# A change to a kernel

A Trainium2 kernel in raw Bass. Each change is traced through the code before it is run; then its result is given, and at the end why.

## The inputs

From the reference program:

~~~python
D_MODEL = 1024
BATCH = 1
SEQ = 256
DEPTH = 2
D_MIX = D_MODEL
CONV_DIM = D_MIX // 2
CONV_GROUPS = 8
CONV_WIDTH = 31
GLA_HEADS = 4
GLA_VAL_DIM = D_MIX // 2
GLA_HEAD_V = GLA_VAL_DIM // GLA_HEADS
GLA_KEY_DIM = GLA_VAL_DIM // 2
GLA_HEAD_K = GLA_KEY_DIM // GLA_HEADS
GATE_RANK = 16
GATE_TAU = 16.0
GLA_CHUNK = 64
IN_COLS = 2 * CONV_DIM + 2 * GLA_KEY_DIM + 2 * GLA_VAL_DIM + GATE_RANK
MEM_LEN = 256
X_HEADS = 4
X_HEAD_DIM = D_MODEL // X_HEADS
D_FF = int(math.ceil(8 * D_MODEL / 3 / 256) * 256)
DEEPNORM_ALPHA = (2 * DEPTH) ** 0.25
DEEPNORM_BETA = (8 * DEPTH) ** -0.25
LN_EPS = 1e-5
GRID_W = 64
CTX_LEN = 256
N_MIXERS = 2
N_MLA_LAYERS = (DEPTH + N_MIXERS - 1) // N_MIXERS
N_POOL_LAYERS = DEPTH // N_MIXERS
MLA_HEADS = 8
QK_NOPE_DIM = 128
QK_ROPE_DIM = 64
V_HEAD_DIM = 128
Q_LORA_RANK = 384
KV_LORA_RANK = 256
MLA_IN_DIM = Q_LORA_RANK + KV_LORA_RANK + QK_ROPE_DIM
ROPE_THETA = 10000.0
Q_BLOCK = 128
POOL_WINDOWS = (2, 4, 8, 16)
N_POOL_GROUPS = 4
def setup_inputs(seed=0):
    out = dict(first_inputs(seed))
    for name, value in second_inputs(seed + 1).items():
        if name != "x":
            out[name + "_2"] = value
    return out
def setup_inputs(seed=0):
    import zlib
    import numpy as np
    out = dict(_drawn_inputs(seed))
    spreads = {}
    factors = {'b_a': 8.0,
     'conv_b': 4.563,
     'conv_ln_g': 6.587,
     'conv_ln_b': 7.6,
     'gla_norm_g': 7.462,
     'ctx_2': 6.357,
     'c_ctx_2': 3.205,
     'b_mod_2': 3.349,
     'mla_q_norm_2': 8.0,
     'mla_kv_norm_2': 8.0,
     'mla_w_uq_2': 4.354,
     'pool_scale_2': 4.647}
    for name, (base, spread) in spreads.items():
        noise = np.random.default_rng([zlib.crc32(name.encode()), seed]).standard_normal(out[name].shape)
        drawn = base * np.exp(spread * noise) if base else spread * noise
        out[name] = __import__('jax').numpy.asarray(drawn.astype(out[name].dtype))
    for name, factor in factors.items():
        out[name] = (out[name] * factor).astype(out[name].dtype)
    return out
~~~

## The kernel

This version passes the check below. Parts that the changes do not touch are left out, as marked.

~~~python
# ... lines 1 to 3 stand in the diff
from concourse import mybir
F32 = mybir.dt.float32
U32 = mybir.dt.uint32
ALU = mybir.AluOpType
ACT = mybir.ActivationFunctionType
AX_X = mybir.AxisListType.X
P = 128
D = 1024
KD = D // P
T = 256
TT = T // P
DEPTH = 2
# ... lines 16 to 19 left out
GH, GK, GV, CHUNK = 4, 64, 128, 64
GF = GH * GK // P
NCHUNK = T // CHUNK
RANK = 16
XH = 4
FF = 2816
KF = FF // P
MH, NOPE, ROPE, VD = 8, 128, 64, 128
QL, KVL = 384, 256
GROUPS, WINDOWS = 4, (2, 4, 8, 16)
PH, NK, TOPK = 8, 128, 16
NEXP = NK * NK
PANEL = KD * 4 * P
SLOTS = 4
AHEAD = 2
NBANK = 4
NEG = -3.0e38
A_PANELS = [("glu", 0), ("glu", 1), ("qk", 0), ("v", 0), ("r", 0), ("xk", 0), ("xv", 0), ("xv", 1),
            ("mix", 0), ("mix", 1), ("xk", 1), ("xq", 0), ("mod", 0), ("xq", 1), ("xo", 0), ("xo", 1)]
# ... lines 39 to 42 left out
B_PANELS = ([("zi", 0), ("zi", 1), ("uq", 0), ("uq", 1), ("ukv", 0), ("wo", 0), ("wo", 1)]
            + [("pq", 0), ("pk", 0), ("pq", 1), ("pq", 2), ("pq", 3)])
C_PANELS = ([("pin", 0), ("pin", 1), ("grp", 0), ("pout", 0), ("pout", 1)]
            + [("pq", 0), ("pk", 0), ("pq", 1), ("pq", 2), ("pq", 3)])
NPANELS = DEPTH * len(A_PANELS) + len(B_PANELS) + len(C_PANELS)
A_TILES = ([("glu", i) for i in range(8)] + [("qk", i) for i in range(4)] + [("v", i) for i in range(2)]
           + [("r", i) for i in range(4)] + [("xk", i) for i in range(4)] + [("upd", i) for i in range(3)]
           + [("xv", i) for i in range(2)] + [("o", i) for i in range(4)] + [("xv", i) for i in range(2, 4)]
           + [("mix", i) for i in range(8)] + [("xk", 4), ("xk", 5)] + [("xq", i) for i in range(8)]
# ... lines 52 to 66 stand in the diff
def columns(widths):
    at, out = 0, {}
# ... lines 69 to 75 left out
VEC_B, NVEC_B = columns([("ln0_g", 8), ("ln0_b", 8), ("ln_g", 32), ("ln_b", 32),
                         ("q_norm", 3), ("kv_norm", 2), ("pool_scale", 8)])
CONST, NCONST = columns([("ident", P), ("cos", 2 * T), ("sin", 2 * T), ("scan", T), ("iota", TOPK),
# ... lines 79 to 81 left out
A_MEM, A_END = columns(LN_W + [
# ... lines 83 to 97 left out
C_MEM, C_END = columns(LN_W + [("zp", KD * (T + 16)), ("s1", 2 * (T + 16)), ("s2", 2 * (T + 16)),
# ... lines 99 to 104 stand in the diff
    ("ring", HOME * 2 * D), ("s12", TT * 2 * PH * NK), ("wk", 2 * NK),
    ("v16", 2 * TOPK), ("i16", 2 * TOPK), ("if", 2 * TOPK), ("cand", T), ("cw", T), ("top", TOPK), ("pos", TOPK),
    ("ab", 2 * TOPK), ("abf", 2 * TOPK), ("oh", T), ("sel", 2 * TOPK), ("idf", TOPK), ("idx", 2 * TOPK),
    ("gate", 2 * TOPK), ("gs", 4), ("dot", 2 * TOPK), ("act", 2 * TOPK), ("wt", 2 * TOPK),
# ... lines 109 to 114 stand in the diff
        assert len(self.order) == len(tiles)
    def at(self, stage, i):
        n = self.order[(stage, i)]
        return n % NBANK, n // NBANK
def build_program(nc, panels, vec_a, vec_b, consts, mask_in, acts, tables, c_rows, out):
    with ExitStack() as ctx:
        def sb(name, cols, dt=F32):
            return ctx.enter_context(nc.sbuf_tensor(name, [P, cols], dt))
        sems = {}
        def sem(name):
            if name not in sems:
                sems[name] = ctx.enter_context(nc.semaphore(name))
            return sems[name]
        ring = sb("weight_ring", SLOTS * PANEL)
        xT = sb("xT", KD * T)
# ... lines 130 to 134 left out
        vb = sb("vb", NVEC_B)
# ... lines 136 to 140 left out
        T_ = [ctx.enter_context(nc.psum_tensor(f"tile{b}", [P, 512], F32)) for b in range(NBANK)]
        M = [ctx.enter_context(nc.psum_tensor(f"misc{b}", [P, 512], F32)) for b in range(4)]
        def cut(mem, name, pat=None, **kw):
            ap = arena[:, mem[name]]
            return ap.rearrange(pat, **kw) if pat else ap
        x3 = xT[:, :].rearrange("p (f t) -> p f t", f=KD)
        mem3 = memT[:, :].rearrange("p (f t) -> p f t", f=KD)
        cond = cut(A_MEM, "cs", "p (c n) -> p c n", c=2)
        ident = cst[:, CONST["ident"]]
        mod4 = modT[:, :].rearrange("p (l j c) -> p l j c", l=DEPTH, c=2)
        xc = cut(A_MEM, "xc", "p (f t) -> p f t", f=KD)
        sq = cut(A_MEM, "sq", "p (f t) -> p f t", f=KD)
        sd, rstd = cut(A_MEM, "sd"), cut(A_MEM, "rstd")
# ... lines 154 to 171 stand in the diff
                if use:
                    self.pe.wait_ge(sem(f"bank_read{b}"), use)
                return T_[b]
            def filled(self, ins, stage, i):
                ins.then_inc(sem(f"bank_filled{self.tiles.at(stage, i)[0]}"), 1)
            def feature_tiles(self, w, stage, first, count, K, rhs, N, ready=None):
                for j in range(count):
                    bank = self.bank(stage, first + j)
                    for k in range(K):
                        c = (j * K + k) * P
                        if ready and j == 0:
                            ready(k)
                        ins = nc.tensor.matmul(bank[:, 0:N], w[:, c:c + P], rhs[:, k, 0:N],
                                               start=(k == 0), stop=(k == K - 1))
                    self.filled(ins, stage, first + j)
# ... lines 187 to 199 left out
        def norm_pe(pe, ln, wait_written, src, n, between=None):
            stat_pe(wait_written, f"{ln}_sum", src, n, M[0][:, 0:T])
            if between:
                between()
            stat_pe(lambda f: pe.wait_ge(sem(f"{ln}_sq"), f + 1), f"{ln}_var", sq, n, M[3][:, T:2 * T])
# ... lines 205 to 217 left out
        def norm_act(act, ln, n, dst, tensor, table, g, b, off=0, func=ACT.Identity, between=None):
# ... lines 219 to 224 left out
            nc.scalar.activation(sd, M[3][:, T:2 * T], ACT.Sqrt, scale=1.0 / (n * P), bias=eps[:, 0:1]
                                 ).then_inc(sem(f"{ln}_sd"), 1)
            for f in range(n):
                act.wait_ge(sem(f"{ln}_scaled"), f + 1)
                nc.scalar.activation(dst[:, f, :], xc[:, f, :], func, scale=vcol(tensor, table, g, off + f),
                                     bias=vcol(tensor, table, b, off + f)).then_inc(sem(f"{ln}_out"), 1)
        class Reader:
            def __init__(self, eng, tiles):
                self.eng, self.tiles = eng, Ring(tiles)
            def full(self, stage, i):
                b, use = self.tiles.at(stage, i)
                self.eng.wait_ge(sem(f"bank_filled{b}"), use + 1)
                return T_[b]
            def free(self, ins, stage, i):
                ins.then_inc(sem(f"bank_read{self.tiles.at(stage, i)[0]}"), 1)
# ... lines 240 to 246 stand in the diff
                    sp.wait_ge(sem("mod_summed"), i + 1)
                else:
                    rd.full(*LAST_TILE.get((stage, i), (stage, 4 * i + 3)))
# ... lines 250 to 256 stand in the diff
                if beside and j == SLOTS - 1:
                    beside()
            if following:
                for j in range(AHEAD):
                    wait_used(*panel_list[max(i for i in range(n) if i % SLOTS == j)])
                    load(n + j, j, "next_landed")
                sp.wait_ge(sem("next_landed"), 16 * AHEAD)
        def first_panels(sp, base):
            for j in range(AHEAD):
                sp.dma_start(ring[:, j * PANEL:(j + 1) * PANEL], panels[base + j]).then_inc(sem("next_landed"), 16)
            sp.wait_ge(sem("next_landed"), 16 * AHEAD)
        def clear_semaphores():
            names = [name for name in sems if not name.startswith("row_landed")]
# ... lines 270 to 274 left out
                def _(sp):
                    clear(sp, 0)
                @block.gpsimd
                def _(pool):
                    clear(pool, 1)
                @block.vector
                def _(dve):
                    clear(dve, 2)
                @block.scalar
                def _(act):
                    clear(act, 3)
        with nc.Block() as block:
            @block.sync
            def _(sp):
                sp.dma_start(xT[:, :], acts[0]).then_inc(sem("x_landed"), 16)
                sp.dma_start(vb[:, :], vec_b).then_inc(sem("vec_landed"), 16)
                first_panels(sp, 0)
            @block.gpsimd
            def _(pool):
                nc.gpsimd.memset(ones[:, :], 1.0).then_inc(sem("ones_set"), 1)
                nc.gpsimd.memset(eps[:, 0:1], LN_EPS).then_inc(sem("eps_set"), 1)
                nc.gpsimd.memset(eps[:, 1:2], RMS_EPS).then_inc(sem("eps_set"), 1)
                nc.gpsimd.memset(small[:, 48:144], 0.0)
            @block.tensor
            def _(pe):
                pe.wait_ge(sem("ones_set"), 1)
                pe.wait_ge(sem("x_landed"), 16)
                for f in range(KD):
                    ins = nc.tensor.matmul(M[0][:, 0:T], ones[:, :], x3[:, f, :], start=(f == 0), stop=(f == KD - 1))
                ins.then_inc(sem("ln1_sum"), 1)
                stat_pe(lambda f: pe.wait_ge(sem("ln1_sq"), f + 1), "ln1_var", sq, KD, M[3][:, T:2 * T])
            @block.vector
            def _(dve):
                dve.wait_ge(sem("x_landed"), 16)
                norm_dve(dve, "ln1", x3, KD)
            @block.scalar
            def _(act):
                act.wait_ge(sem("vec_landed"), 16)
                act.wait_ge(sem("eps_set"), 2)
                norm_act(act, "ln1", KD, x3, vb, VEC_B, "ln0_g", "ln0_b")
# ... lines 315 to 342 left out
        with nc.Fori(0, DEPTH) as layer:
            with nc.Block() as block:
                @block.sync
                def _(sp):
                    sp.dma_start(va[:, :], vec_a[bass.ds(layer, 1)].rearrange("a p c -> (a p) c")
                                 ).then_inc(sem("vec_landed"), 16)
                    sp.dma_start(cst[:, :], consts).then_inc(sem("const_landed"), 16)
                    sp.dma_start(mask[:, :], mask_in).then_inc(sem("const_landed"), 16)
                    def memory_and_conditions():
                        sp.dma_start(memT[:, :], acts[1]).then_inc(sem("mem_landed"), 16)
                        sp.dma_start(cut(A_MEM, "cs"), c_rows).then_inc(sem("c_landed"), 16)
                    stream(sp, A_PANELS, A_TILES, layer * len(A_PANELS), True, memory_and_conditions)
# ... lines 355 to 620 left out
                    dve.wait_ge(sem("gate"), 1)
                    nc.vector.tensor_tensor(flat["z"], flat["z"], flat["za"], ALU.subtract).then_inc(sem("gate"), 1)
                    dve.wait_ge(sem("gate"), 2)
# ... lines 624 to 676 left out
                                                       op0=ALU.mult, op1=ALU.mult).then_inc(sem("gated"), 1)
# ... lines 678 to 736 left out
            clear_semaphores()
        lng, lnb = VEC_B["ln_g"].start, VEC_B["ln_b"].start
        POST = {"g": slice(lng, lng + 32), "b": slice(lnb, lnb + 32)}
        ht = memT[:, :].rearrange("p (a n) -> p a n", a=TT)
        hp = cut(Q_MEM, "hp", "p (f t) -> p f t", f=KD)
        pq = cut(Q_MEM, "pq", "p (j t) -> p j t", j=16)
        s12 = cut(P_MEM, "s12", "p (a n) -> p a n", a=TT)
        def mod_part(l, part, f, c=0):
# ... lines 745 to 753 stand in the diff
        i16 = cut(P_MEM, "i16").bitcast(U32).rearrange("p (b k) -> p b k", b=2)
# ... lines 755 to 764 left out
        idx = cut(P_MEM, "idx").bitcast(U32).rearrange("p (h k) -> p h k", h=2)
        gate = cut(P_MEM, "gate", "p (h k) -> p h k", h=2)
        gs = cut(P_MEM, "gs")
        dot, gelu, weight = cut(P_MEM, "dot"), cut(P_MEM, "act"), cut(P_MEM, "wt")
        diag = cut(P_MEM, "diag", "p (s n) -> p s n", s=NDIAG)
        iota = cst[:, CONST["iota"]]
        class Chain:
            def __init__(self, dve):
                self.dve, self.done = dve, 0
# ... lines 774 to 783 left out
        def select(chain, part, n, l):
# ... lines 785 to 790 left out
            if part == 3:
                chain.best16(top, pos, cand.rearrange("p i j -> p (i j)"), cw)
                nc.vector.tensor_scalar(gs[:, 0:1], top[:, 0:1], -1.0, None, ALU.mult).then_inc(sem("top_made"), 1)
# ... lines 794 to 804 left out
            if part == 5:
                chain(nc.vector.scalar_tensor_tensor(out=idf, in0=selected[:, 0, :], scalar=float(NK),
                                                     in1=selected[:, 1, :], op0=ALU.mult, op1=ALU.add))
# ... lines 808 to 830 stand in the diff
                    rd.read_wait("pq", 4 * g + j)
                bank = e.bank("ps", i)
                for j in range(4):
                    n = 4 * g + j
# ... lines 835 to 884 stand in the diff
                ins = nc.scalar.activation(gated[:, f, :], rd.full(stage, f)[:, 0:T], ACT.Copy,
                                           scale=mod_part(l, part, f))
                rd.free(ins, stage, f)
        def gated_residual_dve(dve, wait, signal):
            for f in range(KD):
                wait(f)
# ... lines 891 to 896 stand in the diff
        kr = cut(B_MEM, "kr", "p (f t) -> p f t", f=2)
# ... lines 898 to 911 left out
        with nc.Block() as block:
            @block.sync
            def _(sp):
                sp.dma_start(hh[:, :, T:2 * T], acts[2].rearrange("p (f t) -> p f t", f=KD)
                             ).then_inc(sem("ctx_landed"), 16)
                stream(sp, B_PANELS, B_TILES, DEPTH * len(A_PANELS), False)
# ... lines 918 to 923 stand in the diff
                e.feature_tiles(w[:, 3 * KD * P:], "zi", 3, 1, KD, hh, 2 * T,
# ... lines 925 to 981 left out
                for i in range(2):
# ... lines 983 to 989 stand in the diff
                act.wait_ge(sem("mod_ready"), 1)
                act.wait_ge(sem("ctx_landed"), 16)
                for f in range(KD):
                    nc.scalar.activation(hh[:, f, T:2 * T], hh[:, f, T:2 * T], ACT.Identity,
                                         scale=mod_part(0, 1, f, 1), bias=mod_part(0, 0, f, 1)
                                         ).then_inc(sem("hc_made"), 1)
                for i in range(3):
                    bank = rd.full("zi", i)
                    nc.scalar.activation(sq[:, i, :], bank[:, 0:T], ACT.Square).then_inc(sem("lsq_made"), 1)
# ... lines 999 to 1027 left out
                for h in range(MH):
                    softmax(h)
                    for a in range(TT):
                        n = 2 * h + a
                        if h:
                            rd.full("ox", h - 1)
# ... lines 1034 to 1040 stand in the diff
                scales = modT[:, :].rearrange("p (l q j) -> p l q j", l=DEPTH, q=6)
                for part in (1, 4):
                    ins = nc.vector.tensor_scalar(scales[:, :, part, :], scales[:, :, part, :], 1.0, None, ALU.add)
                    ins.then_inc(sem("mod_half" if part == 1 else "mod_ready"), 1)
# ... lines 1045 to 1048 left out
                def rotate(out1, out2, x1, x2, c, s, signal):
# ... lines 1050 to 1053 left out
                    for o_, a_, b_, op in ((out1, c, s, ALU.subtract), (out2, s, c, ALU.add)):
                        nc.vector.tensor_tensor(t1, x1, a_, ALU.mult).then_inc(sem("turned"), 1)
# ... lines 1056 to 1097 left out
                for h in range(MH):
# ... lines 1099 to 1106 left out
                    if h:
                        rd.free(nc.vector.tensor_copy(oxb[:, h - 1, :], rd.full("ox", h - 1)[:, 0:T]), "ox", h - 1)
# ... lines 1109 to 1223 stand in the diff
        zp = cut(C_MEM, "zp", "p (f t) -> p f t", f=KD)
# ... lines 1225 to 1227 left out
        invcnt = cst[:, CONST["invcnt"]].rearrange("p (g t) -> p g t", g=GROUPS)
# ... lines 1229 to 1244 stand in the diff
                    e.feature_tiles(e.panel("pin", i), "pin", 4 * i, 4, KD, hc3, T, None if i else modulated)
# ... lines 1246 to 1253 left out
                    e.filled(ins, "grp", j)
# ... lines 1255 to 1265 stand in the diff
                for f in range(KD):
                    rd.free(nc.scalar.activation(zp[:, f, PAD:PAD + T], rd.full("pin", f)[:, 0:T], ACT.Copy), "pin", f)
                for f in range(KD):
# ... lines 1269 to 1280 stand in the diff
                    rd.full("pin", f)
                steps = 0
                for g, w in enumerate(WINDOWS):
                    for f in (2 * g, 2 * g + 1):
                        rd.read_wait("pin", f)
# ... lines 1286 to 1294 left out
                    at = PAD - w // 2
# ... lines 1296 to 1300 left out
                    nc.vector.tensor_tensor(hc3[:, 2 * g:2 * g + 2, :], dst[:, :, 0:T],
# ... lines 1302 to 1313 stand in the diff
def by_partition(v):
# ... lines 1315 to 1330 left out
        c_a, c_g, q, k, v, r, _ = (w[:, cuts[i]:cuts[i + 1]] for i in range(7))
# ... lines 1332 to 1349 left out
    half = ROPE // 2
# ... lines 1351 to 1356 left out
    def peer(l):
        k12 = np.stack([a["peer_k1_2"][l], a["peer_k2_2"][l]], axis=1)
        return {"pq": four(a["peer_w_q_2"][l]), "pk": lambda i: pad(k12.transpose(3, 0, 1, 2).reshape(P, -1))}
# ... lines 1360 to 1367 left out
    grp = a["pool_w_grp_2"][0]
    made = {
        "pin": four(a["pool_w_in_2"][0]), "pout": four(a["pool_w_out_2"][0]),
        "grp": lambda i: pad(np.concatenate([feature_panel(grp[j // 2], [tile(j % 2)])[:, :2 * P] for j in range(8)],
                                            axis=1)), **peer(1)}
# ... lines 1373 to 1415 left out
~~~

## The check

Each version is built for the chip and then run in the instruction-level simulator with its race detector on. The run must end, and the outputs must be finite and agree with the reference within bounds. A version can fail by a data race, a semaphore race, a deadlock, NaN or inf, wrong values, a read of memory that it has not written, or a refusal by the build. The simulator fills memory that was never written with NaN and refuses most reads of bytes that still belong to an earlier tile.

## Change 1, to the kernel above

~~~diff
--- before.py
+++ after.py
@@ -1,3 +1,4 @@
+from collections import deque
 from contextlib import ExitStack
 import numpy as np
 import concourse.bass as bass
@@ -52,15 +53,17 @@
            + [("xk", 6), ("xk", 7)] + [("sc", i) for i in range(8)]
            + [("pt", i) for i in range(4)] + [("ox", i) for i in range(8)] + [("xo", i) for i in range(8)]
            + [("fi", i) for i in range(44)] + [("fo", i) for i in range(8)])
-PEER_TILES = ([("pq", i) for i in range(4)] + [("ps", 0)] + [("pq", i) for i in range(4, 16)]
-              + [("ht", i) for i in range(4)] + [("ps", i) for i in range(1, 8)])
+PEER_TILES = ([("pq", i) for i in range(4)] + [("ps", 0), ("ht", 0), ("ht", 1)]
+              + [("pq", i) for i in range(4, 8)] + [("ps", 1)] + [("pq", i) for i in range(8, 13)] + [("ps", 2)]
+              + [("pq", i) for i in range(13, 16)] + [("ps", 3), ("ht", 2), ("ht", 3)]
+              + [("ps", i) for i in range(4, 8)])
 B_TILES = ([("zi", i) for i in range(7)] + [("uq", i) for i in range(12)] + [("kn", i) for i in range(8)]
            + [("vm", i) for i in range(8)]
            + [t for h in range(MH) for t in [("sc", 2 * h), ("sc", 2 * h + 1)]
               + ([("pt", 2 * h - 2), ("pt", 2 * h - 1), ("ox", h - 1)] if h else [])]
            + [("pt", 14), ("pt", 15), ("ox", 7)] + [("wo", i) for i in range(8)] + PEER_TILES)
-C_TILES = ([("pin", i) for i in range(8)] + [("grp", i) for i in range(8)] + [("pout", i) for i in range(8)]
-           + PEER_TILES)
+C_TILES = ([("out", i) for i in range(4)] + [("pin", i) for i in range(8)] + [("grp", i) for i in range(8)] + [("pout", i) for i in range(8)]
+           + PEER_TILES + [("end", i) for i in range(4)])
 LAST_TILE = {("v", 0): ("v", 1), ("xv", 0): ("xv", 1), ("xv", 1): ("xv", 3), ("zi", 1): ("zi", 6), ("uq", 0): ("uq", 5),
              ("uq", 1): ("uq", 11), ("ukv", 0): ("vm", 7), ("grp", 0): ("grp", 7), ("pk", 0): ("ps", 7),
              **{("fo", i): ("fo", i) for i in range(8)}}
@@ -99,6 +102,8 @@
                                ("pooled", KD * T), ("yg", KD * T)])
 RING = 16
 HOME = 8
+HEADS = TT * PH
+JOINS = {"pq1": 0, "pq2": 48, "pq3": 80, "pk": 112}
 NDIAG = 4
 PAIR = 2
 P_MEM, P_END = columns([
@@ -109,6 +114,29 @@
     ("diag", NDIAG * P)])
 Q_MEM, Q_END = columns([("pad", P_END), ("hp", KD * T), ("pq", 16 * T)])
 assert max(A_END, X_END, F_END, B_END, C_END, P_END, Q_END) <= ARENA
+class Buffers:
+    def __init__(self, panel_list):
+        at = {"pk": panel_list.index(("pk", 0)), **{f"pq{i}": panel_list.index(("pq", i)) for i in range(1, 4)}}
+        queue = deque(("near", i) for i in range(HOME))
+        last, uses = {}, {}
+        self.place, self.use, self.after, self.panel = [], [], [], []
+        for s in range(HEADS * TOPK):
+            for name, first in JOINS.items():
+                if s == first:
+                    for half in range(2):
+                        place = ("far", 2 * (at[name] % SLOTS) + half)
+                        queue.append(place)
+                        last[place] = name
+            place = queue.popleft()
+            queue.append(place)
+            held = last.get(place)
+            self.place.append(place)
+            self.after.append(held if isinstance(held, int) else None)
+            self.panel.append(held if isinstance(held, str) else None)
+            uses[place] = uses.get(place, 0) + 1
+            self.use.append(uses[place])
+            last[place] = s
+        self.total = uses
 class Ring:
     def __init__(self, tiles):
         self.order = {t: n for n, t in enumerate(tiles)}
@@ -154,18 +182,18 @@
         def vcol(tensor, table, name, i=0):
             c = table[name].start + i
             return tensor[:, c:c + 1]
-        def panels_landed(n):
-            return 16 * (n // SLOTS + (n % SLOTS >= AHEAD))
+        def panels_landed(n, ahead=AHEAD):
+            return 16 * (n // SLOTS + (n % SLOTS >= ahead))
         class PE:
-            def __init__(self, pe, panel_list, tiles):
-                self.pe, self.list, self.n, self.tiles = pe, panel_list, 0, Ring(tiles)
+            def __init__(self, pe, panel_list, tiles, ahead=AHEAD):
+                self.pe, self.list, self.n, self.tiles, self.ahead = pe, panel_list, 0, Ring(tiles), ahead
             def panel(self, stage, i):
                 while self.list[self.n][0] == "mod":
                     self.n += 1
                 assert self.list[self.n] == (stage, i), (self.list[self.n], stage, i)
                 n, self.n = self.n, self.n + 1
-                if n >= AHEAD:
-                    self.pe.wait_ge(sem(f"panel_landed{n % SLOTS}"), panels_landed(n))
+                if n >= self.ahead:
+                    self.pe.wait_ge(sem(f"panel_landed{n % SLOTS}"), panels_landed(n, self.ahead))
                 return ring[:, (n % SLOTS) * PANEL:(n % SLOTS + 1) * PANEL]
             def bank(self, stage, i):
                 b, use = self.tiles.at(stage, i)
@@ -240,7 +268,7 @@
             def read_wait(self, stage, i):
                 b, use = self.tiles.at(stage, i)
                 self.eng.wait_ge(sem(f"bank_read{b}"), use + 1)
-        def stream(sp, panel_list, tiles, base, following, beside=None):
+        def stream(sp, panel_list, tiles, base, following, beside=None, ahead=AHEAD):
             rd, n = Reader(sp, tiles), len(panel_list)
             def wait_used(stage, i):
                 if stage == "mod":
@@ -250,7 +278,7 @@
             def load(j, slot, landed):
                 sp.dma_start(ring[:, slot * PANEL:(slot + 1) * PANEL],
                              panels[bass.ds(base + j, 1)].rearrange("a p c -> (a p) c")).then_inc(sem(landed), 16)
-            for j in range(AHEAD, n):
+            for j in range(ahead, n):
                 if j >= SLOTS:
                     wait_used(*panel_list[j - SLOTS])
                 load(j, j % SLOTS, f"panel_landed{j % SLOTS}")
@@ -745,9 +773,12 @@
             return mod4[:, l, part * KD + f, c:c + 1]
         near = cut(P_MEM, "ring", "p (s n) -> p s n", s=HOME)
         far = ring[:, :].rearrange("p (s n) -> p s n", s=RING - HOME)
-        def slot(s):
-            s %= RING
-            return near[:, s, :] if s < HOME else far[:, s - HOME, :]
+        def slot(rows, s):
+            kind, i = rows.place[s]
+            return (near if kind == "near" else far)[:, i, :]
+        def landing(rows, s):
+            kind, i = rows.place[s]
+            return sem(f"row_landed{i if kind == 'near' else HOME + i}")
         scores = cut(P_MEM, "s12", "p (n b k) -> p n b k", n=TT * PH, b=2)
         wk = cut(P_MEM, "wk", "p (b n) -> p b n", b=2)
         v16 = cut(P_MEM, "v16", "p (b k) -> p b k", b=2)
@@ -808,23 +839,24 @@
                 nc.vector.tensor_scalar(idx[:, n % 2, :], idf, float(l * NEXP), None, ALU.add
                                         ).then_inc(sem("idx_made"), 1)
             if part == 6:
-                chain.dve.wait_ge(sem("gate_exp"), max(n, 1))
+                chain.dve.wait_ge(sem("gate_exp"), n + 1)
                 chain(nc.vector.reciprocal(gs[:, 2:3], gs[:, 1:2]))
                 nc.vector.tensor_scalar(gate[:, n % 2, :], gate[:, n % 2, :], gs[:, 2:3], None, ALU.mult
                                         ).then_inc(sem("gate_made"), 1)
         def gate_exp(act, n):
-            act.wait_ge(sem("top_made"), max(n, 1))
+            act.wait_ge(sem("top_made"), n + 1)
             nc.scalar.activation(gate[:, n % 2, :], top, ACT.Exp, bias=gs[:, 0:1], accum_out=gs[:, 1:2]
                                  ).then_inc(sem("gate_exp"), 1)
-        def gather(pool, s):
-            n, k = s // TOPK, s % TOPK
-            pool.indirect_dma_start(slot(s), None, tables,
-                                    bass.IndirectOffsetOnAxis(idx[:, n % 2, k:k + 1], 0)
-                                    ).then_inc(sem(f"row_landed{s % RING}"), 16)
-        def peer_prep_pe(e, rd):
-            def queries(i):
-                e.feature_tiles(e.panel("pq", i), "pq", 4 * i, 4, KD, hp, T,
-                                None if i else lambda k: e.pe.wait_ge(sem("hp_made"), k + 1))
+        def peer_pe(e, rd):
+            pe = e.pe
+            def query(w, i, k, ready=None):
+                bank = e.bank("pq", i) if k == 0 else T_[e.tiles.at("pq", i)[0]]
+                c = ((i % 4) * KD + k) * P
+                if ready:
+                    ready(k)
+                ins = nc.tensor.matmul(bank[:, 0:T], w[:, c:c + P], hp[:, k, :], start=(k == 0), stop=(k == KD - 1))
+                if k == KD - 1:
+                    e.filled(ins, "pq", i)
             def key_scores(i):
                 a, g = i // 4, i % 4
                 for j in range(4):
@@ -835,50 +867,154 @@
                     ins = nc.tensor.matmul(bank[:, j * P:(j + 1) * P], pq[:, n, a * P:(a + 1) * P],
                                            keys[:, n * P:(n + 1) * P], start=True, stop=True)
                 e.filled(ins, "ps", i)
-            queries(0)
+            def turned_rows(i, j):
+                bank = e.bank("ht", i) if j == 0 else T_[e.tiles.at("ht", i)[0]]
+                f = (i % 2) * 4 + j
+                ins = nc.tensor.transpose(bank[:, j * P:(j + 1) * P], hp[:, f, (i // 2) * P:(i // 2 + 1) * P], ident)
+                if j == 3:
+                    e.filled(ins, "ht", i)
+            w = e.panel("pq", 0)
+            for i in range(4):
+                for k in range(KD):
+                    query(w, i, k, None if i else lambda k: pe.wait_ge(sem("hp_made"), k + 1))
             keys = e.panel("pk", 0)
             key_scores(0)
-            for i in range(1, 4):
-                queries(i)
-            for i in range(4):
-                bank = e.bank("ht", i)
+            for i in range(2):
                 for j in range(4):
-                    f = (i % 2) * 4 + j
-                    ins = nc.tensor.transpose(bank[:, j * P:(j + 1) * P], hp[:, f, (i // 2) * P:(i // 2 + 1) * P],
-                                              ident)
-                e.filled(ins, "ht", i)
-            for i in range(1, 8):
-                key_scores(i)
-        def peer_prep_act(act, rd):
-            for i in range(16):
+                    turned_rows(i, j)
+            w = e.panel("pq", 1)
+            for i in range(4, 8):
+                for k in range(KD):
+                    query(w, i, k)
+            key_scores(1)
+            def beside(s):
+                nonlocal w
+                if s in (0, 32):
+                    w = e.panel("pq", 2 + s // 32)
+                if s == 40:
+                    key_scores(2)
+                if s < 64:
+                    query(w, 8 + s // KD, s % KD)
+                if s == 68:
+                    key_scores(3)
+                if 72 <= s < 80:
+                    turned_rows(2 + (s - 72) // 4, s % 4)
+                if s in (84, 88, 92, 96):
+                    key_scores(4 + (s - 84) // 4)
+            for s in range(HEADS * TOPK):
+                a, first, last = s // (PH * TOPK), s % (PH * TOPK) == 0, (s + 1) % (PH * TOPK) == 0
+                pe.wait_ge(sem("diag_made"), s + 1)
+                for b in range(2):
+                    ins = nc.tensor.matmul(M[2 * a + b][:, :], diag[:, s % NDIAG, :],
+                                           slot(e.rows, s)[:, D + b * 512:D + (b + 1) * 512],
+                                           start=first, stop=last)
+                ins.then_inc(sem("row_used"), 1)
+                beside(s)
+        def peer_act(act, rd):
+            def query(i):
                 ins = nc.scalar.activation(pq[:, i, :], rd.full("pq", i)[:, 0:T], ACT.Copy)
                 rd.free(ins, "pq", i)
+            def key_scores(i):
+                ins = nc.scalar.activation(s12[:, i // 4, (i % 4) * 512:(i % 4 + 1) * 512], rd.full("ps", i)[:, :],
+                                           ACT.Copy)
+                rd.free(ins, "ps", i)
+            def turned_rows(i):
+                ins = nc.scalar.activation(ht[:, i // 2, (i % 2) * 512:(i % 2 + 1) * 512], rd.full("ht", i)[:, :],
+                                           ACT.Copy)
+                rd.free(ins, "ht", i)
+            for i in range(4):
+                query(i)
+            key_scores(0)
+            for i in range(2):
+                turned_rows(i)
+            for i in range(4, 8):
+                query(i)
+            key_scores(1)
             gate_exp(act, 0)
+            def beside(s0):
+                if s0 % KD == 2 and 10 <= s0 <= 66:
+                    query(8 + (s0 - 10) // KD)
+                if s0 == 42:
+                    key_scores(2)
+                if s0 == 70:
+                    key_scores(3)
+                if s0 in (78, 82):
+                    turned_rows(2 + (s0 - 78) // 4)
+                if s0 in (86, 90, 94, 98):
+                    key_scores(4 + (s0 - 86) // 4)
+            for s0 in range(0, HEADS * TOPK, PAIR):
+                n, c = s0 // TOPK, s0 % (2 * TOPK)
+                act.wait_ge(sem("dot_made"), s0 + PAIR)
+                nc.scalar.activation(gelu[:, c:c + PAIR], dot[:, c:c + PAIR], ACT.Gelu
+                                     ).then_inc(sem("gelu_made"), 1)
+                if s0 % TOPK == 0:
+                    act.wait_ge(sem("gate_made"), n + 1)
+                act.wait_ge(sem("gelu_made"), s0 // PAIR + 1)
+                for s in range(s0, s0 + PAIR):
+                    k, c = s % TOPK, s % (2 * TOPK)
+                    nc.scalar.activation(weight[:, c:c + 1], gelu[:, c:c + 1], ACT.Copy,
+                                         scale=gate[:, n % 2, k:k + 1]).then_inc(sem("weight_made"), 1)
+                for s in range(s0, s0 + PAIR):
+                    c = s % (2 * TOPK)
+                    act.wait_ge(sem("weight_made"), s + 1)
+                    if s >= NDIAG:
+                        act.wait_ge(sem("row_used"), s - NDIAG + 1)
+                    nc.scalar.activation(diag[:, s % NDIAG, :], ident, ACT.Copy, scale=weight[:, c:c + 1]
+                                         ).then_inc(sem("diag_made"), 1)
+                if s0 % TOPK // PAIR == 4 and n + 1 < HEADS:
+                    gate_exp(act, n + 1)
+                beside(s0)
         def modulated_dve(dst, l, part, signal, f):
             nc.vector.tensor_scalar(dst, x3[:, f, :], mod_part(l, part + 1, f), mod_part(l, part, f),
                                     ALU.mult, ALU.add).then_inc(sem(signal), 1)
-        def peer_prep_dve(dve, rd, l, ln):
+        def peer_dve(dve, rd, l, ln, rows):
             for f in range(KD):
                 dve.wait_ge(sem(f"{ln}_out"), f + 1)
                 modulated_dve(hp[:, f, :], l, 3, "hp_made", f)
-            def key_scores(i):
-                ins = nc.vector.tensor_copy(s12[:, i // 4, (i % 4) * 512:(i % 4 + 1) * 512], rd.full("ps", i)[:, :])
-                rd.free(ins, "ps", i)
             chain = Chain(dve)
-            key_scores(0)
             rd.read_wait("ps", 0)
             for part in range(6):
                 select(chain, part, 0, l)
-            for i in range(4):
-                ins = nc.vector.tensor_copy(ht[:, i // 2, (i % 2) * 512:(i % 2 + 1) * 512], rd.full("ht", i)[:, :])
-                rd.free(ins, "ht", i)
-            for i in range(1, 8):
-                key_scores(i)
-            select(chain, 6, 0, l)
-        def peer_prep_pool(pool):
-            pool.wait_ge(sem("idx_made"), 1)
-            for s in range(HOME):
-                gather(pool, s)
+            def close_tile(a):
+                dve.wait_ge(sem("row_used"), (a + 1) * PH * TOPK)
+                for b in range(2):
+                    nc.vector.tensor_copy(ht[:, a, b * 512:(b + 1) * 512], M[2 * a + b][:, :]
+                                          ).then_inc(sem("tile_closed"), 1)
+            for s0 in range(0, HEADS * TOPK, PAIR):
+                n, part = s0 // TOPK, s0 % TOPK // PAIR
+                if s0 % (PH * TOPK) == 0:
+                    for i in range(2):
+                        rd.read_wait("ht", 2 * (n // PH) + i)
+                for s in range(s0, s0 + PAIR):
+                    c = s % (2 * TOPK)
+                    dve.wait_ge(landing(rows, s), 16 * (l * rows.total[rows.place[s]] + rows.use[s]))
+                    u = slot(rows, s)[:, 0:D]
+                    nc.vector.tensor_tensor_reduce(out=u, in0=u, in1=ht[:, n // PH, :], scale=1.0, scalar=0.0,
+                                                   op0=ALU.mult, op1=ALU.add, accum_out=dot[:, c:c + 1]
+                                                   ).then_inc(sem("dot_made"), 1)
+                if s0 == 0:
+                    select(chain, 6, 0, l)
+                if n + 1 < HEADS and part < 7:
+                    if part == 0 and n % 2:
+                        rd.read_wait("ps", (n + 1) // 2)
+                    select(chain, part, n + 1, l)
+                if s0 % (PH * TOPK) == 0 and s0:
+                    close_tile(s0 // (PH * TOPK) - 1)
+            close_tile(TT - 1)
+        def peer_pool(pool, rd, rows):
+            for s in range(HEADS * TOPK):
+                n, k = s // TOPK, s % TOPK
+                if k == 0:
+                    pool.wait_ge(sem("idx_made"), n + 1)
+                if rows.panel[s] == "pk":
+                    rd.full("ps", 7)
+                elif rows.panel[s]:
+                    rd.full("pq", 4 * int(rows.panel[s][2:]) + 3)
+                if rows.after[s] is not None:
+                    pool.wait_ge(sem("row_used"), rows.after[s] + 1)
+                pool.indirect_dma_start(slot(rows, s), None, tables,
+                                        bass.IndirectOffsetOnAxis(idx[:, n % 2, k:k + 1], 0)
+                                        ).then_inc(landing(rows, s), 16)
         def gated_act(act, rd, stage, l, part):
             gated = sq
             for f in range(KD):
@@ -891,6 +1027,7 @@
                 nc.vector.scalar_tensor_tensor(out=x3[:, f, :], in0=x3[:, f, :], scalar=ALPHA, in1=sq[:, f, :],
                                                op0=ALU.mult, op1=ALU.add).then_inc(sem(signal), 1)
             dve.wait_ge(sem(signal), KD)
+        rows_b, rows_c = Buffers(B_PANELS), Buffers(C_PANELS)
         hh = cut(B_MEM, "h", "p (f t) -> p f t", f=KD)
         cq = cut(B_MEM, "cq", "p (f t) -> p f t", f=3)
         ckv = cut(B_MEM, "ckv", "p (f t) -> p f t", f=2)
@@ -918,6 +1055,7 @@
             @block.tensor
             def _(pe):
                 e = PE(pe, B_PANELS, B_TILES)
+                e.rows = rows_b
                 rd = Reader(pe, B_TILES)
                 w = e.panel("zi", 0)
                 e.feature_tiles(w, "zi", 0, 3, KD, hh, T, lambda k: pe.wait_ge(sem("h_made"), k + 1))
@@ -983,7 +1121,7 @@
                     e.feature_tiles(e.panel("wo", i), "wo", 4 * i, 4, KD, oxb, T,
                                     None if i else lambda k: rd.read_wait("ox", k))
                 norm_pe(pe, "ln1", lambda f: pe.wait_ge(sem("res_made"), f + 1), x3, KD)
-                peer_prep_pe(e, rd)
+                peer_pe(e, rd)
             @block.scalar
             def _(act):
                 rd = Reader(act, B_TILES)
@@ -1034,7 +1172,7 @@
                         rd.free(nc.scalar.activation(ptb_flat[:, a, :], rd.full("pt", n)[:, :], ACT.Copy), "pt", n)
                 gated_act(act, rd, "wo", 0, 2)
                 norm_act(act, "ln1", KD, x3, vb, POST, "g", "b", off=0)
-                peer_prep_act(act, rd)
+                peer_act(act, rd)
             @block.vector
             def _(dve):
                 rd = Reader(dve, B_TILES)
@@ -1109,115 +1247,37 @@
                 rd.free(nc.vector.tensor_copy(oxb[:, MH - 1, :], rd.full("ox", MH - 1)[:, 0:T]), "ox", MH - 1)
                 gated_residual_dve(dve, lambda f: rd.read_wait("wo", f), "res_made")
                 norm_dve(dve, "ln1", x3, KD)
-                peer_prep_dve(dve, rd, 0, "ln1")
+                peer_dve(dve, rd, 0, "ln1", rows_b)
             @block.gpsimd
             def _(pool):
-                peer_prep_pool(pool)
+                peer_pool(pool, Reader(pool, B_TILES), rows_b)
         clear_semaphores()
-        def peer(l):
-            heads = TT * PH
-            base = l * heads * (16 * TOPK // RING)
-            with nc.Block() as block:
-                @block.gpsimd
-                def _(pool):
-                    for s in range(HOME, heads * TOPK):
-                        if s % TOPK == 0:
-                            pool.wait_ge(sem("idx_made"), s // TOPK)
-                        if s >= RING:
-                            pool.wait_ge(sem("row_used"), s - RING + 1)
-                        gather(pool, s)
-                @block.scalar
-                def _(act):
-                    for s0 in range(0, heads * TOPK, PAIR):
-                        n, c = s0 // TOPK, s0 % (2 * TOPK)
-                        act.wait_ge(sem("dot_made"), s0 + PAIR)
-                        nc.scalar.activation(gelu[:, c:c + PAIR], dot[:, c:c + PAIR], ACT.Gelu
-                                             ).then_inc(sem("gelu_made"), 1)
-                        if s0 % TOPK == 0 and n:
-                            act.wait_ge(sem("gate_made"), n)
-                        act.wait_ge(sem("gelu_made"), s0 // PAIR + 1)
-                        for s in range(s0, s0 + PAIR):
-                            k, c = s % TOPK, s % (2 * TOPK)
-                            nc.scalar.activation(weight[:, c:c + 1], gelu[:, c:c + 1], ACT.Copy,
-                                                 scale=gate[:, n % 2, k:k + 1]).then_inc(sem("weight_made"), 1)
-                        for s in range(s0, s0 + PAIR):
-                            c = s % (2 * TOPK)
-                            act.wait_ge(sem("weight_made"), s + 1)
-                            if s >= NDIAG:
-                                act.wait_ge(sem("row_used"), s - NDIAG + 1)
-                            nc.scalar.activation(diag[:, s % NDIAG, :], ident, ACT.Copy, scale=weight[:, c:c + 1]
-                                                 ).then_inc(sem("diag_made"), 1)
-                        if s0 % TOPK // PAIR == 4 and n + 1 < heads:
-                            gate_exp(act, n + 1)
-                @block.tensor
-                def _(pe):
-                    for s in range(heads * TOPK):
-                        a, first, last = s // (PH * TOPK), s % (PH * TOPK) == 0, (s + 1) % (PH * TOPK) == 0
-                        pe.wait_ge(sem("diag_made"), s + 1)
-                        for b in range(2):
-                            ins = nc.tensor.matmul(M[2 * a + b][:, :], diag[:, s % NDIAG, :],
-                                                   slot(s)[:, D + b * 512:D + (b + 1) * 512],
-                                                   start=first, stop=last)
-                        ins.then_inc(sem("row_used"), 1)
-                @block.vector
-                def _(dve):
-                    chain = Chain(dve)
-                    def close_tile(a):
-                        dve.wait_ge(sem("row_used"), (a + 1) * PH * TOPK)
-                        for b in range(2):
-                            nc.vector.tensor_copy(ht[:, a, b * 512:(b + 1) * 512], M[2 * a + b][:, :])
-                    for s0 in range(0, heads * TOPK, PAIR):
-                        n = s0 // TOPK
-                        for s in range(s0, s0 + PAIR):
-                            c = s % (2 * TOPK)
-                            dve.wait_ge(sem(f"row_landed{s % RING}"), base + 16 * (s // RING + 1))
-                            u = slot(s)[:, 0:D]
-                            nc.vector.tensor_tensor_reduce(out=u, in0=u, in1=ht[:, n // PH, :], scale=1.0, scalar=0.0,
-                                                           op0=ALU.mult, op1=ALU.add, accum_out=dot[:, c:c + 1]
-                                                           ).then_inc(sem("dot_made"), 1)
-                        if n + 1 < heads and s0 % TOPK // PAIR < 7:
-                            select(chain, s0 % TOPK // PAIR, n + 1, l)
-                        if s0 % (PH * TOPK) == 0 and s0:
-                            close_tile(s0 // (PH * TOPK) - 1)
-                    close_tile(TT - 1)
-            clear_semaphores()
-        def peer_out_pe(pe):
+        def out_pe(e, rd, tile, closed):
+            e.pe.wait_ge(sem("tile_closed"), closed)
             for i in range(4):
+                bank = e.bank(tile, i)
                 for j in range(2):
                     f = 2 * i + j
                     for a in range(TT):
-                        ins = nc.tensor.transpose(T_[i][:, j * T + a * P:j * T + (a + 1) * P],
+                        ins = nc.tensor.transpose(bank[:, j * T + a * P:j * T + (a + 1) * P],
                                                   ht[:, a, f * P:(f + 1) * P], ident)
-                ins.then_inc(sem("sum_turned"), 1)
-        def peer_out_block(l):
-            with nc.Block() as block:
-                @block.tensor
-                def _(pe):
-                    peer_out_pe(pe)
-                    norm_pe(pe, "ln1", lambda f: pe.wait_ge(sem("res_made"), f + 1), x3, KD)
-                @block.scalar
-                def _(act):
-                    for f in range(KD):
-                        act.wait_ge(sem("sum_turned"), f // 2 + 1)
-                        nc.scalar.activation(sq[:, f, :], T_[f // 2][:, (f % 2) * T:(f % 2 + 1) * T], ACT.Copy,
-                                             scale=mod_part(l, 5, f)).then_inc(sem("gated"), 1)
-                    norm_act(act, "ln1", KD, x3, vb, POST, "g", "b", off=(2 * l + 1) * KD)
-                @block.vector
-                def _(dve):
-                    gated_residual_dve(dve, lambda f: dve.wait_ge(sem("gated"), f + 1), "res_made")
-                    norm_dve(dve, "ln1", x3, KD)
-                @block.sync
-                def _(sp):
-                    if l < DEPTH - 1:
-                        first_panels(sp, DEPTH * len(A_PANELS) + len(B_PANELS))
-                    else:
-                        sp.wait_ge(sem("ln1_out"), KD)
-                        sp.dma_start(out, xT[:, :]).then_inc(sem("out_written"), 16)
-                        sp.wait_ge(sem("out_written"), 16)
-            if l < DEPTH - 1:
-                clear_semaphores()
-        peer(0)
-        peer_out_block(0)
+                e.filled(ins, tile, i)
+        def out_act(act, rd, tile, l, signal):
+            for f in range(KD):
+                bank = rd.full(tile, f // 2)
+                ins = nc.scalar.activation(sq[:, f, :], bank[:, (f % 2) * T:(f % 2 + 1) * T], ACT.Copy,
+                                           scale=mod_part(l, 5, f))
+                if f % 2:
+                    rd.free(ins, tile, f // 2)
+                else:
+                    ins.then_inc(sem(signal), 1)
+        def out_dve(dve, rd, tile, half, signal):
+            def gated(f):
+                if f % 2:
+                    rd.read_wait(tile, f // 2)
+                else:
+                    dve.wait_ge(sem(half), f // 2 + 1)
+            gated_residual_dve(dve, gated, signal)
         PAD = max(WINDOWS) // 2
         W = T + 2 * PAD
         hc3 = cut(C_MEM, "pooled", "p (f t) -> p f t", f=KD)
@@ -1229,16 +1289,29 @@
         with nc.Block() as block:
             @block.sync
             def _(sp):
-                stream(sp, C_PANELS, C_TILES, DEPTH * len(A_PANELS) + len(B_PANELS), False)
+                stream(sp, C_PANELS, C_TILES, DEPTH * len(A_PANELS) + len(B_PANELS), False, ahead=0)
+                sp.wait_ge(sem("ln3_out"), KD)
+                sp.dma_start(out, xT[:, :]).then_inc(sem("out_written"), 16)
+                sp.wait_ge(sem("out_written"), 16)
             @block.gpsimd
             def _(pool):
                 nc.gpsimd.memset(zp[:, :, 0:PAD], 0.0).then_inc(sem("pad_set"), 1)
                 nc.gpsimd.memset(zp[:, :, PAD + T:], 0.0).then_inc(sem("pad_set"), 1)
-                peer_prep_pool(pool)
+                peer_pool(pool, Reader(pool, C_TILES), rows_c)
             @block.tensor
             def _(pe):
-                e = PE(pe, C_PANELS, C_TILES)
+                e = PE(pe, C_PANELS, C_TILES, 0)
+                e.rows = rows_c
                 rd = Reader(pe, C_TILES)
+                for i in range(4):
+                    bank = e.bank("out", i)
+                    for j in range(2):
+                        f = 2 * i + j
+                        for a in range(TT):
+                            ins = nc.tensor.transpose(bank[:, j * T + a * P:j * T + (a + 1) * P],
+                                                      ht[:, a, f * P:(f + 1) * P], ident)
+                    e.filled(ins, "out", i)
+                norm_pe(pe, "ln1", lambda f: pe.wait_ge(sem("res_made"), f + 1), x3, KD)
                 def modulated(k):
                     pe.wait_ge(sem("odd_made" if k % 2 else "even_made"), k // 2 + 1)
                 for i in range(2):
@@ -1255,11 +1328,16 @@
                 for i in range(2):
                     e.feature_tiles(e.panel("pout", i), "pout", 4 * i, 4, KD, yg, T,
                                     None if i else lambda k: rd.read_wait("grp", k))
-                norm_pe(pe, "ln1", lambda f: pe.wait_ge(sem("res_made"), f + 1), x3, KD)
-                peer_prep_pe(e, rd)
+                norm_pe(pe, "ln2", lambda f: pe.wait_ge(sem("res2_made"), f + 1), x3, KD)
+                peer_pe(e, rd)
+                out_pe(e, rd, "end", 2 * TT)
+                norm_pe(pe, "ln3", lambda f: pe.wait_ge(sem("res3_made"), f + 1), x3, KD)
             @block.scalar
             def _(act):
                 rd = Reader(act, C_TILES)
+                out_act(act, rd, "out", 0, "gated")
+                norm_act(act, "ln1", KD, x3, vb, POST, "g", "b", off=KD)
+                act.wait_ge(sem("ln1_out"), KD)
                 for f in range(0, KD, 2):
                     nc.scalar.activation(hc3[:, f, :], x3[:, f, :], ACT.Identity, scale=mod_part(1, 1, f),
                                          bias=mod_part(1, 0, f)).then_inc(sem("even_made"), 1)
@@ -1269,12 +1347,17 @@
                     rd.free(nc.scalar.activation(yg[:, f, :], rd.full("grp", f)[:, 0:T], ACT.Copy,
                                                  scale=vcol(vb, VEC_B, "pool_scale", f)), "grp", f)
                 gated_act(act, rd, "pout", 1, 2)
-                norm_act(act, "ln1", KD, x3, vb, POST, "g", "b", off=2 * KD)
-                peer_prep_act(act, rd)
+                norm_act(act, "ln2", KD, x3, vb, POST, "g", "b", off=2 * KD)
+                peer_act(act, rd)
+                out_act(act, rd, "end", 1, "gated2")
+                norm_act(act, "ln3", KD, x3, vb, POST, "g", "b", off=3 * KD)
             @block.vector
             def _(dve):
                 rd = Reader(dve, C_TILES)
+                out_dve(dve, rd, "out", "gated", "res_made")
+                norm_dve(dve, "ln1", x3, KD)
                 for f in range(1, KD, 2):
+                    dve.wait_ge(sem("ln1_out"), f + 1)
                     modulated_dve(hc3[:, f, :], 1, 0, "odd_made", f)
                 dve.wait_ge(sem("pad_set"), 2)
                 for f in range(KD):
@@ -1302,12 +1385,11 @@
                                             zp[:, 2 * g:2 * g + 2, PAD:PAD + T], ALU.subtract
                                             ).then_inc(sem("pooled"), 1)
                     dve.wait_ge(sem("pooled"), g + 1)
-                gated_residual_dve(dve, lambda f: rd.read_wait("pout", f), "res_made")
-                norm_dve(dve, "ln1", x3, KD)
-                peer_prep_dve(dve, rd, 1, "ln1")
-        clear_semaphores()
-        peer(1)
-        peer_out_block(1)
+                gated_residual_dve(dve, lambda f: rd.read_wait("pout", f), "res2_made")
+                norm_dve(dve, "ln2", x3, KD)
+                peer_dve(dve, rd, 1, "ln2", rows_c)
+                out_dve(dve, rd, "end", "gated2", "res3_made")
+                norm_dve(dve, "ln3", x3, KD)
 def feature_major(x):
     t, d = x.shape
     return np.ascontiguousarray(x.T.reshape(d // P, P, t).transpose(1, 0, 2)).reshape(P, -1)
~~~

### Trace

1. Hunks in order.
 - Import of deque.
 - PEER_TILES is reordered; C_TILES gains ("out",0..3) first and ("end",0..3) last.
 - HEADS=16 and JOINS are added.
 - Class `Buffers` gives each of 256 rows a place, a use count and a predecessor.
 - `panels_landed`, `PE` and `stream` take `ahead`.
 - `slot`/`landing` read `rows`.
 - `gate_exp` and part 6 wait on n+1.
 - `peer_pe/act/dve/pool` merge preparation and row loop.
 - B passes rows_b, and the peer blocks and out blocks go.
 - C absorbs B's out block first and its own last, with sems ln1, ln2, ln3, res_made, res2_made, res3_made, gated, gated2, tile_closed.

2. Banks, PE order against the list. Peer PE: pq0-3, ps0, ht0, ht1, pq4-7, ps1; then in `beside`: pq 8.. begins at s=0, pq(8+s//8). pq8-12 start at s=0,8,16,24,32, ending at s=39; ps2 at 40, after the query line? At s=40 `key_scores(2)` runs first, then pq13 starts at k=0. List: pq8-12, ps2, pq13-15, ps3 (68), ht2, ht3 (72-79), ps4-7. It agrees. The bank of pq is held open during eight s steps, but each tile finishes before the next bank is taken, so order is consistent.

3. ACT order: pq0-3, ps0, ht0-1, pq4-7, ps1, then s0=10: pq8, 18: pq9, 26: pq10, 34: pq11, 42: pq12 then ps2; 50,58,66: pq13-15; 70 ps3; 78, 82 ht2, ht3; 86..98 ps4-7. Frees follow list order. Does key_scores(2) on PE at s=40 read pq 8-11 (a=i//4=0, g=2: n=4g+j=8..11)? `rd.read_wait("pq", 11)` needs ACT's copy of pq11 at s0=34, which sits after diag 34, 35. PE at s=40 has needed diag 41 already, so ACT is past s0=40's diag; fine. ps3 at s=68 needs pq15, freed at s0=66: PE has waited diag 69, made in s0=68. Fine.

4. Deadlock through banks: PE's bank(n) needs read of tile n-4. pq8 at s=0: index of pq8 in PEER = 12, predecessor 8 = pq5, read before. ht2 at 72: preceded four back by pq14, read at s0=58. ps4 at s=84: four back is pq15 or ps3 (order ps3, ht2, ht3, ps4: four back is pq15), done. ps5 at 88: ps3 freed s0=70. ps6 at 92: ht2 at 78. ps7 at 96: ht3 at 82, before. "end"0 after ps7: ps4 freed at 86. Good.

5. DVE needs. `read_wait("ps", (n+1)//2)` at part 0 with n odd: n=1, s0=16 needs ps1 (freed in preparation); n=3, s0=48 needs ps2 (ACT at s0=42); n=5, s0=80 needs ps3 (70); n=7, s0=112 needs ps4 (86); n=9, s0=144 ps5. Wait on count use+1 works as the tile is monotonic. ACT at s0=42 waits dot_made 44, already made by DVE before 48. Which scores row does head n read? Scores view n = a*8+h, s12 filled by i//4, (i%4)*512: two heads per i, head 2i and 2i+1. Head n+1 even reads ps (n+1)/2. Consistent. DVE part-0 read of ht2/3 at s0=128: done at 82.

6. gate chain. `top_made` at part 3 for head n: n+1 total. Earlier `max(n,1)` was due to a clear between. gate_exp(0) runs on ACT after ps1, and select part 3 of head 0 precedes on DVE; part 6 of 0 runs after the first pair's dots, needing gate_exp 1. ACT's gate_exp(n+1) after part index 4 waits top_made n+2, made in DVE part 3. Part 6 waits gate_exp n+2; DVE at part 6 (s0%16=12) and ACT at part 4 needs dots through s0=10. No cycle. ACT at s0=0: dot_made 2, then gate_made 1: DVE order dots, then select 6. Holds. gate[:, (n+1)%2] for head n+1 is written at ACT while weights of n-1 are finished on the same engine; the weight_made waits order it.

7. Head 0's parts 0-5 in preparation: DVE waits ps0 read, and ps0 was copied on DVE before, on ACT now; `rd.read_wait("ps",0)` covers it. pq copies, s12: does P_MEM overlap hp/pq? Q_MEM has pad P_END, so disjoint from P_MEM. But "near" and P_MEM overlap B_MEM/C_MEM arena. P_MEM begins with "ring" or something at lines 110ish: arena overlaps with LN_W, `xc, sq, sd, rstd`. The former code also wrote near and s12 in that block; s12 writes by ACT follow ACT's own norm. In C, though, `out_act(...,"end")` writes sq, and norm ln3 writes xc. sq overlaps P_MEM places such as ring or s12? Last reads: near rows by PE matmul and DVE dots, gelu/dot/diag by ACT and PE. out_act waits for "end" filled, which follows PE's tile_closed 4, which DVE issues after row_used 256. All rows are then finished. Fine as `rd.full` covers. DVE writes of xc in ln3 follow out_dve. Fine.

8. Start of C: the arena. `zp` memset pads on Pool and `sq` from out_act run at block start with B's content dead after clear_semaphores. The old order had the out block before C, with nothing else on Pool. zp is after LN_W in C_MEM, so separate from sq/xc. hc3 ("pooled") likewise. In the new C, does Pool then gather early into near, overlapping zp? Pool waits idx_made 1, from DVE, after ln2. Idx 1 needs ps0, which is after pout and ln2_out. zp's last reader is DVE, earlier in order; yg's reader PE pout matmuls precede. Norm `xc` is read by ACT for ln2_out, all waited by DVE. Good; sq read by PE for variance precedes.

9. ht is memT. PE's "out" transposes read ht from B's close_tile; the block boundary separates. In C, ht rewritten by ACT turned_rows after PE reads long ago. close_tile(0) at s0=128 DVE writes ht[0] after all dots with tile 0 on DVE itself, but same-engine: the reads of ht[0] by dots 126-127 precede; writer follows row_used 128, which implies dot_made. Fine. M banks: M[0..3] accumulate. M[2],M[3] vs norm: ln1/ln2 stats use M[0][:,0:T], M[3][:,T:]. M[0] written by row s=0 after diag 1; sums' readers (DVE mean, ACT sd) done before. ln3 stats write M[0] and M[3] after tile_closed 4. PSUM collisions on T_: ACT only reads other banks while PE fills.

10. B's rows: Pool gathers into far slots 2*(panel%SLOTS)+half. B: list index pq0=7, pk=8, pq1=9, pq2=10, pq3=11: slots 3,0,1,2,3. JOINS: pq1 at 0 → slot 1, pq2 48 → slot 2, pq3 80 → slot 3, pk 112 → slot 0. Pool waits full pq7 (s=8, place first used after the near eight), pq11, pq15, ps7. C: list pin0,1,grp,pout0,1,pq0=5,pk=6,pq1=7,pq2=8,pq3=9: pq1 slot 3, pq2 slot 0, pq3 slot 1, pk slot 2. Slot 1 also held pq0 (5), then pq3 (9). Stream overwrites pq0 after pq3 tile; pq1's slot 3 has no later panel. OK in both: no panel beyond index 11 / 9 shares. But in B slot 3 pq3 loaded over pq0, waits used: pq tile 3. Good.

11. Is Pool's `rd.full("pq",7)` one wait satisfiable exactly? bank_filled counts rise monotonic; fine. Deadlock: Pool at the row joining pq2: at s=48 the place is appended behind the queue of ten, so first use is s=58: wants pq11, filled at PE s=31. pq3 at s=80 appended behind 12 → s=92, wants pq15 filled at s=63. pk at 112 → s=126 wants ps7 filled at s=96. Pool's program order blocks rows 58 on, PE at 31; rows up to 57 are issued. No cycle. `after` predecessor waits row_used of s-10 etc.; no cycle. Idx double buffer: idx[(n+1)%2] for head n+1 rewritten while Pool reads idx of n-1: select part 5 for head n+1 runs at s0%16=10 of head n after DVE's waits for landings of s of head n; those waits follow its waits for head n-1's. DVE has waited each landing of n-1 itself. Good.

12. Row semaphores: landing waits 16*(l*total+use), not cleared between. For l=1 rows_c.total[place] stands in for B's total. Places' totals must match between B and C. B: join order of slots 1,2,3,0; C: 3,0,1,2. Totals depend on place. The far place in the pq1 group (B: far 2,3; C: far 6,7) has more uses than pk's. For C, place far 6 has rows_c.total from s=8, about 256 split 10, 12, 14, 16 ways: roughly 5+3+2+8=18. B's far 6 (pq3 from s=92) has about 10 to 12. So the C wait for far 6, use 1 asks 16*(total_c+1), while the semaphore holds 16*total_b with total_b lower.

13. Checking with numbers: near 0: s=0, then the queue. JOINS loop appends at s=0 before popleft, queue near0-7, far a, far b; period 10. pq1 place: s=8,18,28,38,48; at s=48 new places are appended before the pop. It keeps going to 255. pq3 place in B: first s=92. Counts clearly differ: the pq1 place has five uses (8..48) before pq3's place is used at all, and after joining rates are equal. In C, far 6 is pq1's first; total_c exceeds total_b by at least five. At C row s=8 DVE waits `landing` for 16*(total_c+1), while the semaphore reaches only 16*(total_b+1) with one gather.

14. Does the gather proceed further? Pool's next use of that place waits row_used 9 (after = 8), PE needs diag 9, ACT needs dot_made 10, DVE is stuck at row 8. No further increments of row_landed14 arrive. Row semaphores are exempt from clearing: `if not name.startswith("row_landed")`. Lines 270-274 are left out, but the filter and the `l * rows.total` form both agree that counts persist.

15. Forecast: row order, banks, gates and arena close. The persisting row count compares B's totals to rows_c's, which differ per far place since panel indices differ (9,10,11,8 against 7,8,9,6 modulo 4). On every schedule DVE at C's row 8 waits for a value never reached, with Pool, PE and ACT waiting behind it. Expected result: a hang in the second layer's row loop.

Verdict before the run: it deadlocks (chance of passing: 4 in 100).

### Result

The version deadlocked.

~~~text
DeadlockException: Deadlock detected!
simulate(): machine quiescent with 53 timeline(s) still parked — deadlock:
  core 0 I-11021: parked on SemWait { wait: SyncWait { sync_type: semaphore, id: 197, ant_name: Some("diag_made"), wait_mode: sem_ge_imm, wait_value: Some(9), wait_reg: None }, receive_overhead_ns: 29 }
  core 0 I-12152: parked on SemWait { wait: SyncWait { sync_type: semaphore, id: 203, ant_name: Some("dot_made"), wait_mode: sem_ge_imm, wait_value: Some(10), wait_reg: None }, receive_overhead_ns: 8 }
[cut]
~~~

## Trying a fix

Steps 12 to 14 found it: PE parked at `diag_made` 9 and ACT at `dot_made` 10 are the waiters behind DVE's row 8. The base must be what the first layer put on that place, `rows_b.total`; the counts persist, so only this wait needs it.

~~~diff
--- before.py
+++ after.py
@@ -988,5 +988,5 @@
                 for s in range(s0, s0 + PAIR):
                     c = s % (2 * TOPK)
-                    dve.wait_ge(landing(rows, s), 16 * (l * rows.total[rows.place[s]] + rows.use[s]))
+                    dve.wait_ge(landing(rows, s), 16 * (l * rows_b.total[rows.place[s]] + rows.use[s]))
                     u = slot(rows, s)[:, 0:D]
                     nc.vector.tensor_tensor_reduce(out=u, in0=u, in1=ht[:, n // PH, :], scale=1.0, scalar=0.0,
~~~

For `l` 0 the base stays zero; for `l` 1 it is exactly the count left by the first row loop on each place. Both lists join all four panel slots, so no key is missing, and `rows_b` is bound before `peer_dve` is called. Near totals agree already. The main risk is a fault that the hang hid, in the later rows, the "end" tiles or `ln3`; the printed waits there appear to order everything. Chance of passing: 86 in 100.

The patched version passed the check.

The run confirms the cure: with the base taken from `rows_b.total`, the second row loop ends and the outputs agree; no fault showed behind the hang in the later rows, the "end" tiles or `ln3`. The patched version was not run on a chip. It gives up no overlap of the change. `landing` is waited on at no other printed line. `l * rows_b.total` fits two layers; a third would need both totals.

## Why change 1 failed

By the code's counts, a wait above every increment never ends; the Trainium skill's page on debugging hangs names unsatisfiable semaphore waits as a hang cause. A chip would likely hang too (not run). Before the change, each of the 16 places took 16 rows in either layer, so `base`, 256 for `l` 1, equalled what every place carried over.

The trace in hindsight. The forecast of a hang was right, and steps 12 to 14 decided it. The printed part of the message names only the waits on `diag_made` and `dot_made`; that DVE stood at C's row 8 is read from the code, and the patched run, which differs in that wait's base alone, bears it out. Recounted, far 6 has 18 landings in C and 11 in B, so C's row 8 asked 304 where 192 is the most that could come.

Step 13 is false in "five uses (8..48) before pq3's place is used at all": there are eight before row 92 (8, 18, 28, 38, 48, 60, 72, 84). The excess is seven, so "at least five" stands.

Step 4's "preceded four back by pq14, read at s0=58" is false: it is pq13, read at s0=50; the conclusion holds.

Step 6's "dots through s0=10" is false for ACT: at part 4 of head 0 it waits `dot_made` 10, which rows 8 and 9 complete, so dots through s0=8. No cycle follows either way.

Step 14 noted that the clearing lines are left out and rested on the printed filter and the form of the wait. The patched version passes with B's counts as the base, which bears out that they persist.

To carry over. When semaphores keep counting across blocks and a change lets the blocks map rows to buffers differently, compute each buffer's carried-over count from the earlier block's own map and compare it with the later block's first wait.
